# Two gated attention-convolution layers, a Fourier mixing block and a squared-ReLU MLP

A Trainium2 kernel in Tile, and a series of changes to it. Each change is traced through the code, then its result is given.

The kernel keeps 256 tokens of width 2048 in `x` and passes them through two layers of attention, memory and convolution branches, a Fourier block and an MLP. Except for `w_mod_2`, each weight-matrix tile is loaded by `wsplit` into a "wr" buffer and split by ScalarE and VectorE into a high and a low part, and TensorE forms three products with the activation's parts in PSUM, where tags "acc", "hs" and "tp" use 4, 2 and 2 banks. The large activations share 23 "s4" slots: the transposed inputs `at`, the branch outputs `y`, the gain rows and the `og` tiles that `project` fills. The last call of `gemm_tok_quads` in `project` keeps its weight tiles (four, or two in the MLP), finishes one token block after the other, and lets `after` add the result to `x` and `then` build the next input. Tile places the semaphores and gives a slot at a tile's first write, so the order of first writes within each tag decides what can wait for what.

## The inputs

The reference program's inputs, by name, type and shape:

~~~text
x: float32 [1, 256, 2048]
mem: float32 [1, 256, 2048]
positions: int32 [1, 256]
pre_norm_g: float32 [2, 2048]
w_in: float32 [2, 2048, 4928]
q_norm_g: float32 [2, 512]
w_uq: float32 [2, 512, 1536]
kv_norm_g: float32 [2, 256]
w_ukv: float32 [2, 256, 2048]
conv_w: float32 [2, 3, 512]
mem_norm_g: float32 [2, 2048]
w_mk: float32 [2, 2048, 512]
w_mv: float32 [2, 2048, 512]
w_o: float32 [2, 2048, 2048]
post_norm_g: float32 [2, 2048]
c_2: float32 [1, 2048]
ctx_2: float32 [1, 256, 2048]
c_ctx_2: float32 [2048]
w_mod_2: float32 [1, 2048, 12288]
b_mod_2: float32 [1, 12288]
norm_g_2: float32 [1, 4, 2048]
w_mlp_in_2: float32 [1, 2048, 8192]
w_mlp_out_2: float32 [1, 8192, 2048]
fnet_w_out_2: float32 [1, 2048, 2048]
hgrn_w_in_2: float32 [0, 2048, 10240]
hgrn_lb_2: float32 [1, 2, 2048]
hgrn_gnorm_2: float32 [0, 128]
hgrn_w_out_2: float32 [0, 2048, 2048]
diff_w_qkv_2: float32 [0, 2048, 6144]
diff_lambda_2: float32 [0, 4, 128]
diff_subln_2: float32 [0, 256]
diff_w_out_2: float32 [0, 2048, 2048]
~~~

## The kernel

This version passes the check below.

~~~python
import math
from contextlib import ExitStack
import numpy as np
import concourse.bass as bass
import concourse.tile as tile
from concourse import mybir
from concourse.masks import make_identity
F32 = mybir.dt.float32
F32R = mybir.dt.float32r
I32 = mybir.dt.int32
AF = mybir.ActivationFunctionType
ALU = mybir.AluOpType
AX = mybir.AxisListType
P = 128
D = 2048
S = 256
KD = D // P
EPS = 1e-6
NH = 8
QD = 192
SLOTS = 23
COL_Q, COL_KV, COL_GB, COL_GC, COL_X, COL_QM, COL_G = 0, 512, 832, 1344, 1856, 2368, 2880
def inv_freq():
    f = np.float32
    return (f(1.0) / (f(10000.0) ** (np.arange(0, 64, 2, dtype=f) / f(64)))).astype(f).reshape(1, 32)
def half_turns():
    m = np.zeros((P, P), np.float32)
    for i in range(P):
        m[i + 32 if i % 64 < 32 else i - 32, i] = -1.0 if i % 64 < 32 else 1.0
    return m
def fourier_tables():
    i = np.arange(256)
    ang = 2.0 * np.pi * ((i[:, None] * i[None, :]) % 256) / 256.0
    c, s = np.cos(ang), np.sin(ang)
    a = np.concatenate([c[:, :128], s[:, :128]], axis=1)
    a[:, 128] = c[:, 128]
    return np.stack([a, c, s]).astype(np.float32)
def two_pi_parts():
    rest, parts = 2.0 * math.pi, []
    for _ in range(3):
        e = math.floor(math.log2(rest))
        q = 2.0 ** (e - 7)
        parts.append(math.floor(rest / q) * q)
        rest -= parts[-1]
    parts.append(rest)
    return parts
class Block:
    def __init__(self, tc, a, ctx):
        self.tc, self.nc, self.a = tc, tc.nc, a
        pool = lambda name, bufs, **k: ctx.enter_context(tc.tile_pool(name=name, bufs=bufs, **k))
        self.const = pool("const", 1)
        self.main = pool("main", SLOTS)
        self.wp = pool("wp", 1)
        self.tmp = pool("tmp", 1)
        self.ps = pool("ps", 4, space=bass.MemoryType.PSUM)
        self.n = 0
    def nm(self, s):
        self.n += 1
        return f"{s}_{self.n}"
    def slot(self, shape, dt=F32):
        return self.main.tile(shape, dt, tag="s4", name=self.nm("s4"))
    def t(self, tag, bufs, shape, dt=F32):
        return self.tmp.tile(shape, dt, tag=tag, name=self.nm(tag), bufs=bufs)
    def half(self, shape, dt=F32):
        return self.t("g2", 8, shape, dt)
    def t1(self, shape):
        return self.t("t1", 2, shape)
    def small(self, shape, dt=F32):
        return self.t("sm", 16, shape, dt)
    def acc(self):
        return self.ps.tile([P, 512], F32, tag="acc", name=self.nm("acc"), bufs=4)
    def hs(self):
        return self.ps.tile([P, 512], F32, tag="hs", name=self.nm("hs"), bufs=2)
    def tp(self):
        return self.ps.tile([P, 512], F32, tag="tp", name=self.nm("tp"), bufs=2)
    def spread(self):
        self.flip = not getattr(self, "flip", False)
        return self.tp() if self.flip else self.acc()
    def wsplit(self, src, heads=False):
        nc = self.nc
        shp = list(src.shape)
        n = int(np.prod(shp[1:]))
        raw = self.wp.tile([P, 1024], F32, tag="wr", name=self.nm("wr"), bufs=3)
        hi = self.wp.tile([P, 1024], F32R, tag="wh", name=self.nm("wh"), bufs=4)
        lo = self.wp.tile([P, 1024], F32R, tag="wl", name=self.nm("wl"), bufs=4)
        def view(t):
            t = t[:, :n]
            return t.rearrange("p (a b) -> p a b", a=shp[1])
        nc.sync.dma_start(view(raw), src)
        if heads:
            cut = lambda t, a, b: view(t)[:, :, a:b].rearrange("p k (h c) -> p k h c", h=2)
            full = view(raw).rearrange("p k (h c) -> p k h c", h=2)
            for a, b, part in ((0, 2 * P, full[:, :, :, 0:P]), (2 * P, 2 * QD, full[:, :, :, P:QD])):
                nc.scalar.copy(cut(hi, a, b), part)
                nc.vector.tensor_sub(cut(lo, a, b), part, cut(hi, a, b).bitcast(F32))
        else:
            nc.scalar.copy(hi[:, :n], raw[:, :n])
            nc.vector.tensor_sub(lo[:, :n], raw[:, :n], hi[:, :n].bitcast(F32))
        self.wmod_tick()
        return view(hi), view(lo)
    def mm_tok(self, o, tb, act, wh, wl, first, last):
        nc = self.nc
        xh, xl = (act[:, h, tb * P:(tb + 1) * P] for h in range(2))
        nc.tensor.matmul(o, xh, wh, start=first, stop=False)
        nc.tensor.matmul(o, xh, wl, start=False, stop=False)
        nc.tensor.matmul(o, xl, wh, start=False, stop=last)
    def gemm_tok(self, pairs, wsrc, n, evac):
        ps = [self.acc() for _ in range(2)]
        for i, at in enumerate(pairs):
            hi, lo = self.wsplit(wsrc(i))
            for k in range(2):
                for tb in range(2):
                    self.mm_tok(ps[tb][:, :n], tb, at[:, k], hi[:, k, :], lo[:, k, :], i + k == 0,
                                i == len(pairs) - 1 and k == 1)
        for tb in range(2):
            evac(tb, ps[tb][:, :n])
    def gemm_tok_quads(self, pairs, ks, w3, c0, evac, after=None):
        tiles, n = [], 2 * len(pairs)
        ps = [self.acc()[:, :256] for _ in range(2)]
        def step(tb, i):
            if i // 4 == len(tiles):
                base = min(ks[i // 2])
                tiles.append((base, self.wsplit(w3[:, base:base + 4, c0:c0 + 256])))
            base, (hi, lo) = tiles[i // 4]
            k = ks[i // 2][i % 2] - base
            self.mm_tok(ps[tb], tb, pairs[i // 2][:, i % 2], hi[:, k], lo[:, k], i == 0, i == n - 1)
        if after is None:
            for i in range(n):
                for tb in range(2):
                    step(tb, i)
            for tb in range(2):
                evac(tb, ps[tb])
        else:
            for tb in range(2):
                step(tb, 0)
            for tb in range(2):
                for i in range(1, n):
                    step(tb, i)
                evac(tb, ps[tb])
                after(tb)
    def mm_feat(self, ps, wh, wl, act, first, last):
        nc = self.nc
        def a():
            nc.tensor.matmul(ps, wh, act.rearrange("p h t -> p (h t)"), start=first, stop=last)
        def b():
            nc.tensor.matmul(ps[:, S:], wl, act[:, 0, :], start=False, stop=False)
        if last and not first:
            b()
            a()
        else:
            a()
            b()
    def fold(self, ps, dst=None):
        nc = self.nc
        t = self.t("tf", 3, [P, S])
        nc.scalar.copy(t, ps[:, S:])
        dst = t if dst is None else dst
        nc.vector.tensor_tensor(dst, ps[:, :S], t, op=ALU.add)
        return dst
    def gemm_feat(self, at, w3, c0, evac):
        ps = [self.acc() for _ in range(2)]
        nk = 2 * len(at)
        for i in range(nk // 4):
            hi, lo = self.wsplit(w3[:, 4 * i:4 * i + 4, c0:c0 + 256])
            for kk in range(4):
                k = 4 * i + kk
                for b in range(2):
                    self.mm_feat(ps[b], hi[:, kk, b * P:(b + 1) * P], lo[:, kk, b * P:(b + 1) * P],
                                 at[k // 2][:, k % 2], k == 0, k == nk - 1)
        for b in range(2):
            evac(b, ps[b])
    def rstd(self, ss, n):
        nc = self.nc
        w = ss.shape[-1]
        v = self.small([P, w])
        r = self.small([P, w])
        nc.vector.tensor_scalar(v, ss, 1.0 / n, EPS, op0=ALU.mult, op1=ALU.add)
        nc.gpsimd.tensor_tensor(r, v, self.mhalf[:, :w], op=ALU.pow)
        return r
    def square_sum(self, out, src):
        j = self.t("jk", 1, [P, 512], mybir.dt.bfloat16)
        self.nc.scalar.activation(j[:, :src.shape[-1]], src, AF.Square, accum_out=out)
    def sum_rstd(self, ss, n):
        s = self.small([P, 2])
        self.nc.vector.tensor_reduce(out=s, in_=ss, axis=AX.X, op=ALU.add)
        return self.rstd(s, n)
    def block_rstd(self, ss, n):
        s = self.small([P, 1])
        self.nc.vector.tensor_reduce(out=s, in_=ss, axis=AX.X, op=ALU.add)
        return self.rstd(s, n)
    def across(self, r):
        nc = self.nc
        ps = self.tp()
        for tb in range(2):
            dg = self.t1([P, P])
            nc.vector.tensor_scalar(dg, self.ident, r[:, tb:tb + 1], None, op0=ALU.mult)
            nc.tensor.matmul(ps[:, tb * P:(tb + 1) * P], self.ones, dg, start=True, stop=True)
        rb = self.t("rb", 1, [P, S])
        nc.scalar.copy(rb, ps[:, :S])
        return rb
    def split_into(self, dst, src):
        self.nc.scalar.copy(dst[0], src)
        self.nc.vector.tensor_sub(dst[1], src, dst[0].bitcast(F32))
    def transpose_scaled(self, cols, nk, g):
        nc = self.nc
        out = []
        for kp in range(nk // 2):
            ps = self.spread()
            for j in range(2):
                for tb in range(2):
                    o = j * S + tb * P
                    nc.tensor.transpose(ps[:, o:o + P], cols(tb, 2 * kp + j), self.ident)
            at = self.slot([P, 2, 2, S], F32R)
            for j in range(2):
                k = 2 * kp + j
                src = ps[:, j * S:(j + 1) * S]
                nc.scalar.activation(at[:, j, 0, :], src, AF.Copy, scale=g[:, k:k + 1])
                nc.vector.scalar_tensor_tensor(at[:, j, 1, :], in0=src, scalar=g[:, k:k + 1],
                                               in1=at[:, j, 0, :].bitcast(F32), op0=ALU.mult, op1=ALU.subtract)
            out.append(at)
        return out
    def transposed_block(self, x, tb, r, put):
        nc = self.nc
        for c in range(4):
            xs = self.half([P, 512])
            nc.scalar.activation(xs, x[:, tb, c * 512:(c + 1) * 512], AF.Copy, scale=r)
            ps = self.spread()
            for j in range(4):
                nc.tensor.transpose(ps[:, j * P:(j + 1) * P], xs[:, j * P:(j + 1) * P], self.ident)
            put(c, ps)
    def setup(self):
        nc, a, c = self.nc, self.a, self.const
        self.ident = c.tile([P, P], F32, name="ident")
        make_identity(nc, self.ident)
        self.ones = c.tile([P, P], F32, name="ones")
        nc.vector.memset(self.ones, 1.0)
        self.mhalf = c.tile([P, 2], F32, name="mhalf")
        nc.vector.memset(self.mhalf, -0.5)
        self.ones_r = c.tile([P, P], F32R, name="ones_r")
        nc.vector.tensor_copy(self.ones_r, self.ones)
        self.rot = c.tile([P, P], F32, name="rot")
        nc.scalar.dma_start(self.rot, a["rot"])
        self.col = {}
        def bring(items, name):
            n = sum(s.shape[0] for _, s in items)
            r = self.t1([P, P])
            at = 0
            for key, s in items:
                nc.scalar.dma_start(r[at:at + s.shape[0], :], s)
                at += s.shape[0]
            ps = self.tp()
            nc.tensor.transpose(ps[:, :n], r[:n, :], self.ident[:n, :n])
            t = c.tile([P, n], F32, name=name)
            nc.vector.tensor_copy(t, ps[:, :n])
            at = 0
            for key, s in items:
                self.col[key] = t[:, at:at + s.shape[0]]
                at += s.shape[0]
        self.bring = bring
    def rope(self):
        nc, a, c = self.nc, self.a, self.const
        pi = self.small([P, 2], I32)
        nc.scalar.dma_start(pi, a["positions"].rearrange("o (b p) -> p (o b)", p=P))
        fr = self.t1([P, 32])
        nc.scalar.dma_start(fr, a["inv_freq"].to_broadcast([P, 32]))
        pf = self.small([P, 2])
        nc.vector.tensor_copy(pf, pi)
        ang = self.t1([P, 2, 32])
        for tb in range(2):
            nc.vector.tensor_scalar(ang[:, tb], fr, pf[:, tb:tb + 1], None, op0=ALU.mult)
        magic = 1.5 * 2.0 ** 23
        parts = two_pi_parts()
        w = self.half([P, 4, 2, 32])
        big, near, turn, r = (w[:, i] for i in range(4))
        def nearest(dst, src, unit):
            nc.vector.tensor_scalar(dst, src, 1.0 / unit, magic, op0=ALU.mult, op1=ALU.add)
            nc.vector.tensor_scalar(dst, dst, magic, None, op0=ALU.subtract)
        def less(dst, k, unit, src):
            nc.vector.scalar_tensor_tensor(dst, in0=k, scalar=-unit, in1=src, op0=ALU.mult, op1=ALU.add)
        nearest(big, ang, 2.0 * math.pi * 8192)
        less(near, big, 8192 * parts[0], ang)
        for p in parts[1:]:
            less(near, big, 8192 * p, near)
        nearest(turn, near, 2.0 * math.pi)
        less(r, big, 8192 * parts[0], ang)
        less(r, turn, parts[0], r)
        for p in parts[1:]:
            less(r, big, 8192 * p, r)
            less(r, turn, p, r)
        lim = 3.1415925
        nc.vector.tensor_scalar(r, r, lim, -lim, op0=ALU.min, op1=ALU.max)
        nc.vector.scalar_tensor_tensor(near, in0=r, scalar=-1.0, in1=r, op0=ALU.mult, op1=ALU.max)
        nc.vector.tensor_scalar(near, near, -1.0, math.pi / 2, op0=ALU.mult, op1=ALU.add)
        rep = self.half([P, 2, 2, 4, 32])
        for f, src in ((0, near), (1, r)):
            nc.scalar.activation(rep[:, f, :, 0], src, AF.Sin)
            for i in range(1, 4):
                nc.vector.tensor_copy(rep[:, f, :, i], rep[:, f, :, 0])
        ps = self.tp()
        for f in range(2):
            for tb in range(2):
                nc.tensor.transpose(ps[:, (2 * f + tb) * P:(2 * f + tb + 1) * P],
                                    rep[:, f, tb].rearrange("p a b -> p (a b)"), self.ident)
        self.table = c.tile([P, 2, S], F32, name="table")
        nc.scalar.copy(self.table.rearrange("p a b -> p (a b)"), ps)
    def rotate(self, dst, z):
        nc = self.nc
        ps = self.tp()
        nc.tensor.matmul(ps[:, :S], self.rot, z, start=True, stop=True)
        t = self.t1([P, S])
        nc.vector.tensor_tensor(t, ps[:, :S], self.table[:, 1], op=ALU.mult)
        nc.vector.tensor_tensor(dst, z, self.table[:, 0], op=ALU.mult)
        nc.vector.tensor_tensor(dst, dst, t, op=ALU.add)
    def wmod_init(self):
        nc, a = self.nc, self.a
        t = self.small([P, KD])
        self.cs = self.const.tile([P, KD], F32, name="cs")
        nc.scalar.activation(t, self.col["c"], AF.Tanh, scale=0.5)
        nc.vector.tensor_scalar(self.cs, self.col["c"], 0.5, None, op0=ALU.mult)
        nc.vector.scalar_tensor_tensor(self.cs, in0=t, scalar=1.0, in1=self.cs, op0=ALU.add, op1=ALU.mult)
        self.wm3 = a["w_mod_2"][0].rearrange("(k p) n -> p k n", p=P)
        self.mod = {}
        self.rate = 0.0
        self.credit = 0.0
        self.wm_done = 0
        self.wm_gen = self.wmod_steps()
        for i in (0, 1, 3, 4):
            self.mod[i] = self.const.tile([P, KD], F32, name=f"mod{i}")
    def wmod_steps(self):
        nc, a = self.nc, self.a
        for i in (1, 0, 4, 3, 2, 5):
            if i in (2, 5):
                self.mod[i] = self.row_gain(a["norm_g_2"][0, 1:2] if i == 2 else a["norm_g_2"][0, 3:4])
            for h in range(2):
                c0 = i * D + h * 1024
                acc = self.wp.tile([P, 1024], F32, tag="wma", name=self.nm("wma"), bufs=1)
                for k in range(KD):
                    w = self.wp.tile([P, 1024], F32, tag="wmr", name=self.nm("wmr"), bufs=2)
                    nc.sync.dma_start(w, self.wm3[:, k, c0:c0 + 1024])
                    if k == 0:
                        nc.vector.tensor_scalar(acc, w, self.cs[:, 0:1], None, op0=ALU.mult)
                    else:
                        nc.vector.scalar_tensor_tensor(acc, in0=w, scalar=self.cs[:, k:k + 1], in1=acc,
                                                       op0=ALU.mult, op1=ALU.add)
                    if k < KD - 1:
                        yield
                if i in (2, 5):
                    b = self.wp.tile([P, 1024], F32, tag="wmr", name=self.nm("wmr"), bufs=2)
                    nc.sync.dma_start(b[0:1, :], a["b_mod_2"][:, c0:c0 + 1024])
                    nc.vector.tensor_tensor(acc[0:1, :], acc[0:1, :], b[0:1, :], op=ALU.add)
                    hi = self.wp.tile([P, 1024], F32R, tag="wh", name=self.nm("wh"), bufs=4)
                    lo = self.wp.tile([P, 1024], F32R, tag="wl", name=self.nm("wl"), bufs=4)
                    self.split_into((hi, lo), acc)
                    for j in range(2):
                        ps = self.tp()
                        nc.tensor.matmul(ps, self.ones_r, hi[:, j * 512:(j + 1) * 512], start=True, stop=False)
                        nc.tensor.matmul(ps, self.ones_r, lo[:, j * 512:(j + 1) * 512], start=False, stop=True)
                        g = self.mod[i][2 * h + j]
                        nc.vector.tensor_tensor(g, ps, g, op=ALU.mult)
                else:
                    ps = self.tp()
                    for j in range(8):
                        nc.tensor.matmul(ps[:, j:j + 1], acc[:, j * P:(j + 1) * P], self.ones[:, 0:1],
                                         start=True, stop=True)
                    bc = self.col["b0" if i < 2 else "b1"]
                    b0 = (i % 3) * KD + 8 * h
                    nc.vector.tensor_tensor(self.mod[i][:, 8 * h:8 * h + 8], ps[:, :8], bc[:, b0:b0 + 8], op=ALU.add)
                yield
    def wmod_tick(self):
        self.credit = min(self.credit + self.rate, 2.0)
        while self.credit >= 1.0 and self.wm_done < self.limit:
            self.credit -= 1.0
            self.wmod_until(self.wm_done + 1)
    def wmod_until(self, n):
        while self.wm_done < n:
            next(self.wm_gen, None)
            self.wm_done += 1
    def row_gain(self, row):
        ts = [self.slot([P, 1024]) for _ in range(2)]
        parts = [ts[c // 2][:, (c % 2) * 512:(c % 2 + 1) * 512] for c in range(4)]
        for c in range(4):
            self.nc.sync.dma_start(parts[c], row[:, c * 512:(c + 1) * 512].to_broadcast([P, 512]))
        return parts
    def project(self, x, pairs, w3, ks, gain, og=None, then=None, tail=None, before_last=None, hold=False):
        nc = self.nc
        fresh = og is None
        if fresh:
            og = [self.slot([P, 2, 512]) for _ in range(4)]
        ss, sx = self.small([P, 2, 5]), self.small([P, 2, 4])
        ready, done = [], [0]
        def evac(c, off, tb, ps):
            n = ps.shape[-1]
            o = og[c][:, tb, off:off + n]
            if not fresh:
                nc.vector.tensor_tensor(o, ps, o, op=ALU.add)
                ps = o
            i = c + (off > 0)
            self.square_sum(ss[:, tb, i:i + 1], ps)
            nc.vector.tensor_tensor(o, ps, gain[c][:, off:off + n], op=ALU.mult)
        def after(tb):
            r = self.block_rstd(ss[:, tb], D)
            for c in range(4):
                xc = x[:, tb, c * 512:(c + 1) * 512]
                nc.vector.scalar_tensor_tensor(xc, in0=og[c][:, tb, :], scalar=r, in1=xc, op0=ALU.mult, op1=ALU.add)
                if tail is None:
                    self.square_sum(sx[:, tb, c:c + 1], xc)
                else:
                    tail(tb, c, xc)
            if then is not None:
                ready.append(self.block_rstd(sx[:, tb], D))
                if tb == 1 or not hold:
                    while done[0] < len(ready):
                        then(done[0], ready[done[0]])
                        done[0] += 1
        for c in range(3):
            self.gemm_tok(pairs, lambda i: w3[:, ks[i][0]:ks[i][1] + 1:ks[i][1] - ks[i][0], c * 512:(c + 1) * 512],
                          512, lambda tb, ps: evac(c, 0, tb, ps))
        self.gemm_tok_quads(pairs, ks, w3, 1536, lambda tb, ps: evac(3, 0, tb, ps))
        if before_last is not None:
            before_last()
        self.gemm_tok_quads(pairs, ks, w3, 1792, lambda tb, ps: evac(3, 256, tb, ps), after)
    def head(self, qk, scale, v, evac):
        nc = self.nc
        sc = self.hs()
        for qb in range(2):
            o = sc[:, qb * S:(qb + 1) * S]
            for i, (q, k) in enumerate(qk):
                nc.tensor.matmul(o, q[:, qb * P:(qb + 1) * P], k, start=(i == 0), stop=(i == len(qk) - 1))
        m = self.small([P, 2])
        nc.vector.tensor_reduce(out=m, in_=sc.rearrange("p (a b) -> p a b", a=2), axis=AX.X, op=ALU.max)
        nc.vector.tensor_scalar(m, m, -scale, None, op0=ALU.mult)
        p = self.t("hp", 2, [P, 2, S])
        rs = self.small([P, 2])
        for qb in range(2):
            nc.scalar.activation(p[:, qb], sc[:, qb * S:(qb + 1) * S], AF.Exp, bias=m[:, qb:qb + 1], scale=scale,
                                 accum_out=rs[:, qb:qb + 1])
        nc.vector.reciprocal(rs, rs)
        for qb in range(2):
            nc.vector.tensor_scalar(p[:, qb], p[:, qb], rs[:, qb:qb + 1], None, op0=ALU.mult)
        ps = self.hs()
        for kc in range(2):
            for qb in range(2):
                o = kc * S + qb * P
                nc.tensor.transpose(ps[:, o:o + P], p[:, qb, kc * P:(kc + 1) * P], self.ident)
        pt = self.t("ht", 1, [P, 2, S])
        nc.scalar.copy(pt.rearrange("p a b -> p (a b)"), ps)
        out = self.hs()
        for kc in range(2):
            nc.tensor.matmul(out[:, :S], v(kc), pt[:, kc], start=(kc == 0), stop=(kc == 1))
        evac(out[:, :S])
    def gated(self, y, j, out, gate):
        nc = self.nc
        t = self.t("tg", 2, [P, S])
        nc.vector.scalar_tensor_tensor(t, in0=out, scalar=0.5, in1=gate, op0=ALU.mult, op1=ALU.mult)
        self.split_into((y[:, j, 0, :], y[:, j, 1, :]), t)
    def gate_group(self, at, w3, c0, dst):
        nc = self.nc
        def evac(b, ps):
            z = self.fold(ps, dst[:, b])
            th = self.t("tt", 1, [P, S])
            nc.scalar.activation(th, z, AF.Tanh, scale=0.5)
            nc.vector.scalar_tensor_tensor(z, in0=th, scalar=1.0, in1=z, op0=ALU.add, op1=ALU.mult)
        self.gemm_feat(at, w3, c0, evac)
    def memory_transposed(self, l):
        nc, a = self.nc, self.a
        mem = a["mem"][0].rearrange("(b p) n -> p b n", p=P)
        ss = self.small([P, 2, 4])
        at = []
        for c in range(4):
            mt = self.slot([P, 2, 512])
            nc.sync.dma_start(mt, mem[:, :, c * 512:(c + 1) * 512])
            k0 = l * KD + 4 * c
            at += self.transpose_scaled(lambda tb, k: mt[:, tb, k * P:(k + 1) * P], 4, self.col["mem"][:, k0:k0 + 4])
            for tb in range(2):
                self.square_sum(ss[:, tb, c:c + 1], mt[:, tb, :])
        r = self.sum_rstd(ss, D)
        return at, r, self.across(r)
    def memory(self, l, at, r, rb):
        nc, a = self.nc, self.a
        mk = self.slot([P, 4, S])
        wk = a["w_mk"][l].rearrange("(k p) n -> p k n", p=P)
        wv = a["w_mv"][l].rearrange("(k p) n -> p k n", p=P)
        for g in range(2):
            def evac(b, ps):
                z = self.fold(ps, mk[:, 2 * g + b])
                nc.vector.tensor_tensor(z, z, rb, op=ALU.mult)
            self.gemm_feat(at, wk, g * 256, evac)
        mv = self.slot([P, 2, 512])
        self.gemm_tok(at, lambda i: wv[:, 2 * i:2 * i + 2, :], 512,
                      lambda tb, ps: nc.scalar.activation(mv[:, tb], ps, AF.Copy, scale=r[:, tb:tb + 1]))
        return mk, mv
    def layer_input(self, l, x):
        nc = self.nc
        at = []
        g = self.col["pre"][:, l * KD:(l + 1) * KD]
        def take(tb, r):
            if not at:
                at.extend(self.slot([P, 2, 2, S], F32R) for _ in range(8))
            e = slice(tb * P, (tb + 1) * P)
            def put(q, ps):
                for j in range(4):
                    k = 4 * q + j
                    hi, lo = (at[k // 2][:, k % 2, h, e] for h in range(2))
                    src = ps[:, j * P:(j + 1) * P]
                    nc.scalar.activation(hi, src, AF.Copy, scale=g[:, k:k + 1])
                    nc.vector.scalar_tensor_tensor(lo, in0=src, scalar=g[:, k:k + 1], in1=hi.bitcast(F32),
                                                   op0=ALU.mult, op1=ALU.subtract)
            self.transposed_block(x, tb, r, put)
        return at, take
    def layer(self, l, at, mk, mv):
        nc, a = self.nc, self.a
        wi = a["w_in"][l].rearrange("(k p) n -> p k n", p=P)
        def latent(c0, n, rank, key, nk):
            z = self.slot([P, 2, n])
            sq = self.small([P, 2])
            def evac(tb, ps):
                nc.scalar.copy(z[:, tb], ps)
                self.square_sum(sq[:, tb:tb + 1], z[:, tb, 0:rank])
            self.gemm_tok(at, lambda i: wi[:, 2 * i:2 * i + 2, c0:c0 + n], n, evac)
            rz = self.rstd(sq, rank)
            for tb in range(2):
                nc.scalar.activation(z[:, tb, 0:rank], z[:, tb, 0:rank], AF.Copy, scale=rz[:, tb:tb + 1])
            return z, lambda: self.transpose_scaled(lambda tb, k: z[:, tb, k * P:(k + 1) * P], nk,
                                                    self.col[key][:, nk * l:nk * l + nk])
        zq, make_ql = latent(COL_Q, 512, 512, "q", 4)
        zk, make_kl = latent(COL_KV, 320, 256, "kv", 2)
        qm = self.slot([P, 4, S])
        for g in range(2):
            self.gemm_feat(at, wi, COL_QM + g * 256, lambda b, ps: self.fold(ps, qm[:, 2 * g + b]))
        ql = make_ql()
        kl = make_kl()
        kd = self.t1([P, 2, 2, 64])
        for i in range(2):
            nc.gpsimd.tensor_copy(kd[:, :, i, :], zk[:, :, 256:320])
        ps = self.tp()
        for tb in range(2):
            nc.tensor.transpose(ps[:, tb * P:(tb + 1) * P], kd[:, tb].rearrange("p a b -> p (a b)"), self.ident)
        kz = self.t1([P, S])
        nc.scalar.copy(kz, ps[:, :S])
        kpe = self.t("kpe", 1, [P, S])
        self.rotate(kpe, kz)
        y = {}
        def mem_pair(g):
            gt = self.half([P, 2, S])
            self.gate_group(at, wi, COL_G + 1536 + g * 256, gt)
            y[6 + g] = self.slot([P, 2, 2, S], F32R)
            for j in range(2):
                h = 2 * g + j
                self.head([(qm[:, h], mk[:, h])], P ** -0.5, lambda kc: mv[:, kc, h * P:(h + 1) * P],
                          lambda out: self.gated(y[6 + g], j, out, gt[:, j]))
        wq = a["w_uq"][l].rearrange("(k p) n -> p k n", p=P)
        wkv = a["w_ukv"][l].rearrange("(k p) n -> p k n", p=P)
        def lift(g):
            qn, kn, vt = (self.half([P, 2, S]) for _ in range(3))
            qpe = self.t("qpe", 2, [P, S])
            ps = [self.acc() for _ in range(3)]
            for i in range(2):
                hi, lo = self.wsplit(wq[:, 2 * i:2 * i + 2, 2 * g * QD:(2 * g + 2) * QD], heads=True)
                for kk in range(2):
                    act, first, last = ql[i][:, kk], i + kk == 0, i + kk == 2
                    for j in range(3):
                        e = slice(j * P, (j + 1) * P)
                        self.mm_feat(ps[j], hi[:, kk, e], lo[:, kk, e], act, first, last)
            for j in range(2):
                self.fold(ps[j], qn[:, j])
            self.rotate(qpe, self.fold(ps[2]))
            ps = [self.acc() for _ in range(2)]
            pv = self.tp()
            hi, lo = (t.rearrange("p k (h c) -> p k h c", c=P)
                      for t in self.wsplit(wkv[:, :, g * 512:(g + 1) * 512]))
            for kk in range(2):
                for j in range(2):
                    self.mm_feat(ps[j], hi[:, kk, 2 * j], lo[:, kk, 2 * j], kl[0][:, kk], kk == 0, kk == 1)
            for tb in range(2):
                o = pv[:, tb * S:(tb + 1) * S].rearrange("p (a b) -> p a b", a=2)
                for kk in range(2):
                    xh, xl = (kl[0][:, kk, h, tb * P:(tb + 1) * P] for h in range(2))
                    wh, wl = hi[:, kk, 1::2], lo[:, kk, 1::2]
                    nc.tensor.matmul(o, xh, wh, start=(kk == 0), stop=False)
                    nc.tensor.matmul(o, xh, wl, start=False, stop=False)
                    nc.tensor.matmul(o, xl, wh, start=False, stop=(kk == 1))
            for j in range(2):
                self.fold(ps[j], kn[:, j])
            nc.scalar.copy(vt.rearrange("p a b -> p (a b)"), pv)
            return qn, qpe, kn, vt
        def main_pair(g, parts):
            qn, qpe, kn, vt = parts
            gt = self.half([P, 2, S])
            self.gate_group(at, wi, COL_G + g * 256, gt)
            y[g] = self.slot([P, 2, 2, S], F32R)
            for j in range(2):
                e = slice(64 * j, 64 * j + 64)
                self.head([(qn[:, j], kn[:, j]), (qpe[e], kpe[e])], QD ** -0.5,
                          lambda kc: vt[:, kc, j * P:(j + 1) * P],
                          lambda out: self.gated(y[g], j, out, gt[:, j]))
        cw = self.col["conv"][:, 12 * l:12 * l + 12]
        def conv_half(g):
            gz = self.half([P, 2, S])
            u = self.t("u", 1, [P, 2, S + 2])
            nc.gpsimd.memset(u[:, :, 0:1], 0.0)
            nc.gpsimd.memset(u[:, :, S + 1:S + 2], 0.0)
            self.gemm_feat(at, wi, COL_GC + g * 256, lambda b, ps: self.fold(ps, gz[:, b]))
            def evac_u(b, ps):
                t = self.fold(ps)
                nc.vector.tensor_tensor(u[:, b, 1:S + 1], t, gz[:, b], op=ALU.mult)
            self.gemm_feat(at, wi, COL_X + g * 256, evac_u)
            cv = self.half([P, 2, S])
            for b in range(2):
                w = lambda j: cw[:, 4 * j + 2 * g + b:4 * j + 2 * g + b + 1]
                nc.vector.tensor_scalar(cv[:, b], u[:, b, 0:S], w(0), None, op0=ALU.mult)
                for j in (1, 2):
                    nc.vector.scalar_tensor_tensor(cv[:, b], in0=u[:, b, j:j + S], scalar=w(j), in1=cv[:, b],
                                                   op0=ALU.mult, op1=ALU.add)
            def evac_b(b, ps):
                t = self.fold(ps)
                nc.vector.tensor_tensor(cv[:, b], cv[:, b], t, op=ALU.mult)
            self.gemm_feat(at, wi, COL_GB + g * 256, evac_b)
            gt = self.half([P, 2, S])
            self.gate_group(at, wi, COL_G + 1024 + g * 256, gt)
            y[4 + g] = self.slot([P, 2, 2, S], F32R)
            for b in range(2):
                self.gated(y[4 + g], b, cv[:, b], gt[:, b])
        mem_pair(0)
        lifted = lift(0)
        mem_pair(1)
        for g in range(4):
            main_pair(g, lifted)
            if g < 3:
                lifted = lift(g + 1)
        gain = self.row_gain(a["post_norm_g"][l:l + 1])
        conv_half(0)
        conv_half(1)
        order = (6, 7, 0, 1, 2, 3, 4, 5)
        return ([y[i] for i in order], a["w_o"][l].rearrange("(k p) n -> p k n", p=P),
                [(2 * i, 2 * i + 1) for i in order], gain)
    def fnet_prepare(self):
        nc = self.nc
        self.tables = []
        for i in range(3):
            raw = self.half([P, 2, 256])
            nc.sync.dma_start(raw, self.a["fourier"][i].rearrange("(b p) n -> p b n", p=P))
            if i == 0:
                self.tables.append(raw)
            else:
                t = self.slot([P, 2, 2, 256], F32R)
                self.split_into((t[:, :, 0, :], t[:, :, 1, :]), raw)
                self.tables.append(t)
        gs, sh = self.small([P, KD]), self.small([P, KD])
        nc.vector.tensor_scalar(gs, self.mod[1], 1.0, None, op0=ALU.add)
        nc.vector.tensor_tensor(gs, gs, self.col["n0"], op=ALU.mult)
        nc.vector.tensor_scalar(sh, self.mod[0], float(S), None, op0=ALU.mult)
        self.fscale = gs, sh
    def fnet_take(self, tb, r):
        t = self.tables[0][:, tb]
        self.nc.vector.tensor_scalar(t, t, r, None, op0=ALU.mult)
    def fnet(self, x):
        nc, a = self.nc, self.a
        ta, cg, sg = self.tables
        gs, sh = self.fscale
        pt = {}
        for gp in range(4):
            for nh in range(2):
                w = self.half([P, 2, 256])
                c = 4 * gp + nh
                for j in range(2):
                    k = c + 2 * j
                    ps = self.spread()[:, :256]
                    for tb in range(2):
                        nc.tensor.matmul(ps, x[:, tb, k * P:(k + 1) * P], ta[:, tb, :], start=(tb == 0), stop=(tb == 1))
                    nc.scalar.activation(w[:, j], ps, AF.Copy, scale=gs[:, k:k + 1])
                nc.vector.tensor_tensor(w[:, :, 0], w[:, :, 0], sh[:, c:c + 3:2], op=ALU.add)
                t = self.slot([P, 2, 2, 256], F32R)
                self.split_into((t[:, :, 0, :], t[:, :, 1, :]), w)
                pt[gp, nh] = t
        zt, ks = [], []
        for gp in range(4):
            for mh in range(2):
                ps, p1 = self.acc(), self.tp()
                m = slice(mh * P, (mh + 1) * P)
                def mm(o, tab, cols):
                    n = 0
                    for nh in range(2):
                        for ti, pi in ((0, 0), (0, 1), (1, 0)):
                            nc.tensor.matmul(o, tab[:, nh, ti, m], pt[gp, nh][:, :, pi, cols], start=(n == 0), stop=(n == 5))
                            n += 1
                mm(ps[:, 0:256].rearrange("p (a b) -> p a b", a=2), cg, slice(0, 128))
                mm(ps[:, 256:512].rearrange("p (a b) -> p a b", a=2), sg, slice(128, 256))
                mm(p1[:, 0:2].rearrange("p (a b) -> p a b", a=2), cg, slice(128, 129))
                u = ps[:, 0:256].rearrange("p (a b) -> p a b", a=2)
                v = self.t1([P, 2, 128])
                nc.scalar.copy(v.rearrange("p a b -> p (a b)"), ps[:, 256:512])
                nc.gpsimd.memset(v[:, :, 0:1], 0.0)
                z = self.half([P, 2, 256])
                nc.vector.tensor_tensor(z[:, :, 0:128], u, v, op=ALU.subtract)
                nc.vector.tensor_tensor(z[:, :, 255:128:-1], u[:, :, 1:128], v[:, :, 1:128], op=ALU.add)
                nc.vector.tensor_copy(z[:, :, 128], p1[:, 0:2])
                t = self.slot([P, 2, 2, S], F32R)
                self.split_into((t[:, :, 0, :], t[:, :, 1, :]), z)
                zt.append(t)
                ks.append((4 * gp + mh, 4 * gp + mh + 2))
        return zt, a["fnet_w_out_2"][0].rearrange("(k p) n -> p k n", p=P), ks, self.mod[2]
    def mlp_input(self, x):
        nc = self.nc
        at = []
        gs = self.small([P, KD])
        sh = self.mod[3]
        nc.vector.tensor_scalar(gs, self.mod[4], 1.0, None, op0=ALU.add)
        nc.vector.tensor_tensor(gs, gs, self.col["n2"], op=ALU.mult)
        def take(tb, r):
            if not at:
                at.extend(self.slot([P, 2, 2, S], F32R) for _ in range(8))
            e = slice(tb * P, (tb + 1) * P)
            def put(q, ps):
                h = self.half([P, 4, P])
                for j in range(4):
                    k = 4 * q + j
                    nc.vector.tensor_scalar(h[:, j], ps[:, j * P:(j + 1) * P], gs[:, k:k + 1], sh[:, k:k + 1],
                                            op0=ALU.mult, op1=ALU.add)
                for i in range(2):
                    t = at[2 * q + i]
                    self.split_into((t[:, :, 0, e], t[:, :, 1, e]), h[:, 2 * i:2 * i + 2])
            self.transposed_block(x, tb, r, put)
        return at, take
    def mlp(self, x, at, out):
        nc, a = self.nc, self.a
        w1 = a["w_mlp_in_2"][0].rearrange("(k p) n -> p k n", p=P)
        w2 = a["w_mlp_out_2"][0].rearrange("(k p) n -> p k n", p=P)
        hid, parts = {}, 8
        def rise(q):
            hid[q] = []
            for g in range(4):
                t = self.slot([P, 2, 2, S], F32R)
                hid[q].append(t)
                def evac(b, ps):
                    s = self.fold(ps)
                    nc.vector.scalar_tensor_tensor(s, in0=s, scalar=0.0, in1=s, op0=ALU.max, op1=ALU.mult)
                    self.split_into((t[:, b, 0, :], t[:, b, 1, :]), s)
                self.gemm_feat(at, w1, q * 1024 + g * 256, evac)
        og = []
        def fall(q):
            for c in range(4):
                if q == 0:
                    og.append(self.slot([P, 2, 512]))
                o = og[c]
                def evac(tb, ps):
                    if q == 0:
                        nc.scalar.copy(o[:, tb], ps)
                    else:
                        nc.vector.tensor_tensor(o[:, tb], ps, o[:, tb], op=ALU.add)
                self.gemm_tok(hid[q], lambda i: w2[:, 8 * q + 2 * i:8 * q + 2 * i + 2, c * 512:(c + 1) * 512], 512, evac)
        rise(0)
        for q in range(1, parts):
            rise(q)
            fall(q - 1)
        self.wmod_until(192)
        k0 = 8 * (parts - 1)
        self.project(x, hid[parts - 1], w2, [(k0 + 2 * i, k0 + 2 * i + 1) for i in range(4)], self.mod[5], og=og,
                     tail=lambda tb, c, xc: nc.sync.dma_start(out[tb * P:(tb + 1) * P, c * 512:(c + 1) * 512], xc))
    def run(self):
        nc, a = self.nc, self.a
        self.setup()
        ng = a["norm_g_2"]
        vec = lambda t: t.rearrange("l (k p) -> (l k) p", p=P)
        self.bring([("mem", vec(a["mem_norm_g"]))], "cols_m")
        self.rate, self.limit, self.credit = 0.0, 128, 0.0
        mem = self.memory_transposed(0)
        self.bring([("pre", vec(a["pre_norm_g"])), ("n0", vec(ng[0, 0:1])), ("n2", vec(ng[0, 2:3])),
                    ("c", vec(a["c_2"])), ("q", vec(a["q_norm_g"])), ("kv", vec(a["kv_norm_g"]))], "cols_a")
        b = a["b_mod_2"]
        self.bring([("conv", a["conv_w"].rearrange("l j (k p) -> (l j k) p", p=P)),
                    ("b0", vec(b[:, 0:2 * D])), ("b1", vec(b[:, 3 * D:5 * D]))], "cols_b")
        kv = self.memory(0, *mem)
        x = self.const.tile([P, 2, D], F32, name="x")
        sx = self.small([P, 2, 4])
        for c in range(4):
            nc.sync.dma_start(x[:, :, c * 512:(c + 1) * 512],
                              a["x"][0].rearrange("(b p) n -> p b n", p=P)[:, :, c * 512:(c + 1) * 512])
            for tb in range(2):
                self.square_sum(sx[:, tb, c:c + 1], x[:, tb, c * 512:(c + 1) * 512])
        at, take = self.layer_input(0, x)
        for tb in range(2):
            take(tb, self.block_rstd(sx[:, tb], D))
        self.rope()
        self.wmod_init()
        self.rate = 0.56
        args = self.layer(0, at, *kv)
        got = []
        at, take = self.layer_input(1, x)
        self.project(x, *args, then=take, hold=True, before_last=lambda: got.append(self.memory_transposed(1)))
        kv = self.memory(1, *got[0])
        args = self.layer(1, at, *kv)
        self.wmod_until(128)
        self.rate, self.limit = 1.0, 160
        self.fnet_prepare()
        self.project(x, *args, then=self.fnet_take)
        self.wmod_until(160)
        args = self.fnet(x)
        at, take = self.mlp_input(x)
        self.project(x, *args, then=take)
        self.rate, self.limit = 0.2, 192
        self.mlp(x, at, a["out"])
_INS = ["x", "mem", "positions", "pre_norm_g", "w_in", "q_norm_g", "w_uq", "kv_norm_g", "w_ukv", "conv_w",
        "mem_norm_g", "w_mk", "w_mv", "w_o", "post_norm_g", "c_2", "w_mod_2", "b_mod_2", "norm_g_2",
        "w_mlp_in_2", "w_mlp_out_2", "fnet_w_out_2"]
_CONSTS = [("inv_freq", inv_freq), ("fourier", fourier_tables), ("rot", half_turns)]
def kernel(**inputs):
    import concourse.bacc as bacc
    from concourse.bass_utils import run_bass_kernel_spmd
    nc = bacc.Bacc("TRN2", target_bir_lowering=False, num_devices=1)
    arrays, args = {}, {}
    given = [(n, np.ascontiguousarray(inputs[n])) for n in _INS]
    given += [(n, f()) for n, f in _CONSTS]
    for name, arr in given:
        arrays[f"in_{name}_dram"] = arr
        args[name] = nc.dram_tensor(f"in_{name}_dram", arr.shape, mybir.dt.from_np(arr.dtype),
                                    kind="ExternalInput").ap()
    out = nc.dram_tensor("out_0_dram", (1, S, D), F32, kind="ExternalOutput").ap()
    args["out"] = out[0]
    with tile.TileContext(nc) as tc, ExitStack() as ctx:
        Block(tc, args, ctx).run()
    r = run_bass_kernel_spmd(nc, [arrays], core_ids=[0])
    return r.results[0]["out_0_dram"]
~~~

## The check

Each version is built for the chip and then run in the instruction-level simulator with its race detector on. The run must end, and the outputs must be finite and agree with the reference within bounds. A version can fail by a data race (a PSUM bank conflict among them), a semaphore race, a deadlock, NaN or inf, wrong values, a read of memory that it has not written, or a refusal by the build. The simulator fills memory that was never written with NaN and refuses most reads of bytes that still belong to an earlier tile. Tile gives a tile its slot at its first write; tiles of one tag take their slots in the order in which the code first writes them, while other ready work may be reordered; a deadlock over slots is found when the kernel is built.

## Change 1, to the kernel above

~~~diff
--- before.py
+++ after.py
@@ -467,7 +467,8 @@
         ss = self.small([P, 2, 4])
         at = []
         for c in range(4):
-            mt = self.slot([P, 2, 512])
+            mt = self.wp.tile([P, 1024], F32, tag="wr", name=self.nm("wr"), bufs=3)
+            mt = mt.rearrange("p (b n) -> p b n", b=2)
             nc.sync.dma_start(mt, mem[:, :, c * 512:(c + 1) * 512])
             k0 = l * KD + 4 * c
             at += self.transpose_scaled(lambda tb, k: mt[:, tb, k * P:(k + 1) * P], 4, self.col["mem"][:, k0:k0 + 4])
~~~

The change loads each quarter of `mem` in `memory_transposed` into a "wr" tile of `wp`, viewed as `[P, 2, 512]`, instead of into an "s4" slot of `main`. Two things are to be checked: whether the rearranged `mt` gives the DMA, the transposes and `square_sum` the same elements as before, and whether the three "wr" buffers can rotate between `mt` and `raw` with every reader finished, including inside `before_last`.

The "wr" tile holds 1024 fp32 per partition, and `mt.rearrange("p (b n) -> p b n", b=2)` puts block b at columns b * 512 to b * 512 + 511. The DMA source `mem[:, :, c * 512:(c + 1) * 512]` is [128, 2, 512]. With k from 0 to 3, `mt[:, tb, k * P:(k + 1) * P]` stays inside block tb, and `square_sum` takes all 512 columns of `mt[:, tb, :]`. Every reader gets the elements that the DMA placed for it.

Each `mt` has ten readers, eight transposes and two `square_sum` activations. The transposes need PSUM banks that are drained into `at`. Inside `before_last`, "s4" holds eight `y`, the second gain tile and four `og`, which is 13; eight `at` tiles make 21 of 23, so no drain waits; at the first call "s4" is empty. The fourth `mt` takes its buffer after one of the earlier three has been read. The `raw` tiles that follow feed four "wh" and four "wl" tiles, exactly the four buffers of each tag. No reader of `mt` depends on a later "wr" tile, so the rotation always advances.

Verdict: it passes the check.

Result: the version passed the check.

## Change 2, to the kernel above

~~~diff
--- before.py
+++ after.py
@@ -221,13 +221,17 @@
         return out
     def transposed_block(self, x, tb, r, put):
         nc = self.nc
-        for c in range(4):
-            xs = self.half([P, 512])
-            nc.scalar.activation(xs, x[:, tb, c * 512:(c + 1) * 512], AF.Copy, scale=r)
-            ps = self.spread()
-            for j in range(4):
-                nc.tensor.transpose(ps[:, j * P:(j + 1) * P], xs[:, j * P:(j + 1) * P], self.ident)
-            put(c, ps)
+        for h in range(2):
+            xs = self.slot([P, 1024])
+            for c in range(2):
+                nc.scalar.activation(xs[:, c * 512:(c + 1) * 512],
+                                     x[:, tb, h * 1024 + c * 512:h * 1024 + (c + 1) * 512], AF.Copy, scale=r)
+            for c in range(2):
+                ps = self.spread()
+                for j in range(4):
+                    nc.tensor.transpose(ps[:, j * P:(j + 1) * P], xs[:, c * 512 + j * P:c * 512 + (j + 1) * P],
+                                        self.ident)
+                put(2 * h + c, ps)
     def setup(self):
         nc, a, c = self.nc, self.a, self.const
         self.ident = c.tile([P, P], F32, name="ident")
@@ -381,13 +385,12 @@
         for c in range(4):
             self.nc.sync.dma_start(parts[c], row[:, c * 512:(c + 1) * 512].to_broadcast([P, 512]))
         return parts
-    def project(self, x, pairs, w3, ks, gain, og=None, then=None, tail=None, before_last=None, hold=False):
+    def project(self, x, pairs, w3, ks, gain, og=None, then=None, tail=None, before_last=None):
         nc = self.nc
         fresh = og is None
         if fresh:
             og = [self.slot([P, 2, 512]) for _ in range(4)]
         ss, sx = self.small([P, 2, 5]), self.small([P, 2, 4])
-        ready, done = [], [0]
         def evac(c, off, tb, ps):
             n = ps.shape[-1]
             o = og[c][:, tb, off:off + n]
@@ -407,11 +410,7 @@
                 else:
                     tail(tb, c, xc)
             if then is not None:
-                ready.append(self.block_rstd(sx[:, tb], D))
-                if tb == 1 or not hold:
-                    while done[0] < len(ready):
-                        then(done[0], ready[done[0]])
-                        done[0] += 1
+                then(tb, self.block_rstd(sx[:, tb], D))
         for c in range(3):
             self.gemm_tok(pairs, lambda i: w3[:, ks[i][0]:ks[i][1] + 1:ks[i][1] - ks[i][0], c * 512:(c + 1) * 512],
                           512, lambda tb, ps: evac(c, 0, tb, ps))
@@ -786,7 +785,7 @@
         args = self.layer(0, at, *kv)
         got = []
         at, take = self.layer_input(1, x)
-        self.project(x, *args, then=take, hold=True, before_last=lambda: got.append(self.memory_transposed(1)))
+        self.project(x, *args, then=take, before_last=lambda: got.append(self.memory_transposed(1)))
         kv = self.memory(1, *got[0])
         args = self.layer(1, at, *kv)
         self.wmod_until(128)
~~~

The change stages `transposed_block` through two 1024-column "s4" tiles instead of four "g2" tiles, and drops `hold`, so `then` runs right after each token block. Two things are to be checked: whether each `xs` slice gives `put` the columns its index names, and whether the tb=1 matmuls and evacuations can finish and free "s4" slots while `xs` and `at` of `take(0)` wait for them.

The activations fill `xs[:, c * 512:(c + 1) * 512]` from column h * 1024 + c * 512 of `x`, and the transposes read `xs` at c * 512 + j * P. That is column (2 * h + c) * 512 + j * P of `x`, and `put(2 * h + c, ps)` uses k = 4 * q + j with q = 2 * h + c. Index and data agree for all 16 blocks.

`step(tb, 0)` runs for both blocks first, so `ps[0]` and `ps[1]` own "acc" banks before any `spread` tile of `take(0)`. When `take(0)` starts in layer 0, "s4" holds eight `y`, one gain tile, four `og` and eight tiles for `memory(1)`: 21 of 23. `xs` and `at` soon wait. The remaining tb=1 steps need only `ps[1]`, the `y` tiles and the four weight tiles, already split during tb=0. `evac` reads the gain tile and writes into existing `og` tiles, and `after(1)`, up to its call of `then`, reads `og` and updates `x`. None of this touches `at`, so it runs and returns 13 slots. The eight `at` tiles and the `xs` tiles then fit beside the eight memory tiles.

Verdict: it passes the check.

Result: the version passed the check.

## Change 3, to the kernel above

~~~diff
--- before.py
+++ after.py
@@ -132,9 +132,7 @@
                 evac(tb, ps[tb])
         else:
             for tb in range(2):
-                step(tb, 0)
-            for tb in range(2):
-                for i in range(1, n):
+                for i in range(n):
                     step(tb, i)
                 evac(tb, ps[tb])
                 after(tb)
@@ -381,13 +379,12 @@
         for c in range(4):
             self.nc.sync.dma_start(parts[c], row[:, c * 512:(c + 1) * 512].to_broadcast([P, 512]))
         return parts
-    def project(self, x, pairs, w3, ks, gain, og=None, then=None, tail=None, before_last=None, hold=False):
+    def project(self, x, pairs, w3, ks, gain, og=None, then=None, tail=None, before_last=None):
         nc = self.nc
         fresh = og is None
         if fresh:
             og = [self.slot([P, 2, 512]) for _ in range(4)]
         ss, sx = self.small([P, 2, 5]), self.small([P, 2, 4])
-        ready, done = [], [0]
         def evac(c, off, tb, ps):
             n = ps.shape[-1]
             o = og[c][:, tb, off:off + n]
@@ -407,11 +404,7 @@
                 else:
                     tail(tb, c, xc)
             if then is not None:
-                ready.append(self.block_rstd(sx[:, tb], D))
-                if tb == 1 or not hold:
-                    while done[0] < len(ready):
-                        then(done[0], ready[done[0]])
-                        done[0] += 1
+                then(tb, self.block_rstd(sx[:, tb], D))
         for c in range(3):
             self.gemm_tok(pairs, lambda i: w3[:, ks[i][0]:ks[i][1] + 1:ks[i][1] - ks[i][0], c * 512:(c + 1) * 512],
                           512, lambda tb, ps: evac(c, 0, tb, ps))
@@ -786,7 +779,7 @@
         args = self.layer(0, at, *kv)
         got = []
         at, take = self.layer_input(1, x)
-        self.project(x, *args, then=take, hold=True, before_last=lambda: got.append(self.memory_transposed(1)))
+        self.project(x, *args, then=take, before_last=lambda: got.append(self.memory_transposed(1)))
         kv = self.memory(1, *got[0])
         args = self.layer(1, at, *kv)
         self.wmod_until(128)
~~~

The change drops `hold`, so `then` follows each token block at once, and runs every tb=0 step of the last `gemm_tok_quads` before the first tb=1 step. Two things are to be checked: whether `ps[1]` can get its "acc" slot behind the `spread` tiles of `take(0)`, and whether the "s4" slots `at` needs are freed by tb=1 work that does not depend on `at`.

`take(0)` calls `spread` four times, which alternates tags, so it writes two "acc" and two "tp" tiles before `ps[1]` is first written. Their sources `xs` come from `half`, tag "g2" with 8 buffers, of which four are used here; layer 0's own "g2" tiles were consumed in making `y`. All four groups of transposes therefore run without any "s4" slot, and two "tp" banks hold the two "tp" tiles. On "acc", `ps[0]`, two `spread` tiles and `ps[1]` make four, the number of buffers. `ps[1]` gets its bank even while `put` is waiting.

"s4" then holds eight `y`, one gain tile, four `og` and eight tiles for `memory(1)`, 21 of 23, so `at[0]` and `at[1]` fit and `at[2]` waits. The tb=1 matmuls read `y` and the four weight tiles kept in `tiles`; `evac` and, up to its call of `then`, `after(1)` use `ps[1]`, the gain, `og` and `x`. None of them reads `at`. They finish and return 13 slots, and the six remaining `at` tiles take theirs.

Verdict: it passes the check.

Result: the version passed the check.

## Change 4, on top of change 2

~~~diff
--- before.py
+++ after.py
@@ -132,9 +132,7 @@
                 evac(tb, ps[tb])
         else:
             for tb in range(2):
-                step(tb, 0)
-            for tb in range(2):
-                for i in range(1, n):
+                for i in range(n):
                     step(tb, i)
                 evac(tb, ps[tb])
                 after(tb)
@@ -391,6 +389,7 @@
         if fresh:
             og = [self.slot([P, 2, 512]) for _ in range(4)]
         ss, sx = self.small([P, 2, 5]), self.small([P, 2, 4])
+        ready, done = [], [0]
         def evac(c, off, tb, ps):
             n = ps.shape[-1]
             o = og[c][:, tb, off:off + n]
~~~

The change makes the last `gemm_tok_quads` run all tb=0 steps, with `evac` and `after`, before the first tb=1 step, and adds the lists `ready` and `done`, which nothing reads. Two things are to be checked: whether the weight tiles kept in `tiles` stay valid until the tb=1 steps read them, and whether `ps[1]` can get its "acc" slot while `xs` and `at` of `take(0)` wait for "s4" slots.

`project` passes eight pairs in layer 0, so n is 16 and `i // 4` runs from 0 to 3: four calls of `wsplit`, all in the tb=0 pass. Tags "wh" and "wl" have four buffers each, and in layer 0 no other tile of these tags is first written between the first of the four and the tb=1 steps. The kept tiles stay valid. `ready` and `done` are Python lists that emit nothing.

At `take(0)`, "s4" holds eight `y`, the second gain tile, four `og` and eight tiles for `memory(1)`: 21 of 23. `xs` for h = 0 and `at[0]` fill it; `xs` is transposed and gives way to `at[1]`; `at[2]` waits. `xs` for h = 1 comes after `at[2]` and `at[3]`, so its two `spread` tiles are never written. One of them is an "acc" tile, and in the code it precedes `ps[1]`, whose first write now follows `after(0)`. So `ps[1]` waits for that tile, the tile for `xs`, `xs` for `at[2]`, and `at[2]` for slots that only the tb=1 work or the later `memory(1)`, whose "acc" tiles come after `ps[1]`, frees. The circle closes.

Verdict: it deadlocks.

Result: the version deadlocked.

~~~text
DeadlockException: Deadlock detected!
Tile u_1621_7666 (needed by I-7667, InstMemset from kernel.py::598) is waiting for a slot of tag 'u' of pool 'tmp' (bufs=1); all of that tag's slots are held by u_1539_7226.
Tile wh_1003_4802 (needed by I-4805, InstTensorCopy from kernel.py::97) is waiting for a slot of tag 'wh' of pool 'wp' (bufs=4); all of that tag's slots are held by wh_944_4495, wh_947_4513, wh_951_4534, wh_954_4552.
Tile wr_1013_4873 (needed by I-4876, InstDMACopy from kernel.py::89) is waiting for a slot of tag 'wr' of pool 'wp' (bufs=3); all of that tag's slots are held by wr_1002_4801, wr_1006_4826, wr_1009_4848.
Tile wma_1090_5269 (needed by I-5272, InstTensorScalarPtr from kernel.py::343) is waiting for a slot of tag 'wma' of pool 'wp' (bufs=1); all of that tag's slots are held by wma_890_4242.
[cut]
~~~
